# A change to a kernel

A Trainium2 kernel in Tile. Each change is traced through the code before it is run; then its result is given, and at the end why.

## The inputs

From the reference program:

~~~python
D_MODEL = 1024
BATCH = 1
SEQ = 1024
DEPTH = 1
DEC_BATCH = 8
DEC_SEQ = 1
PAST_LEN = 8192
PAGE_SIZE = 128
N_META = 16
D_MIX = D_MODEL
HG_WIDTH = D_MIX // 2
HG_HEAD_DIM = 128
HG_HEADS = HG_WIDTH // HG_HEAD_DIM
HG_CHUNK = 64
SSM_WIDTH = D_MIX - HG_WIDTH
SSM_HEAD_DIM = 64
SSM_HEADS = SSM_WIDTH // SSM_HEAD_DIM
SSM_GROUPS = 2
SSM_STATE = 128
SSM_CHUNK = 128
CONV_WIDTH = 4
CONV_DIM = SSM_WIDTH + 2 * SSM_GROUPS * SSM_STATE
D_FF = 2816
D_IN_PROJ = 4 * HG_WIDTH + SSM_WIDTH + CONV_DIM + SSM_HEADS
SPLITS = (HG_WIDTH, 2 * HG_WIDTH, 3 * HG_WIDTH, 4 * HG_WIDTH,
          4 * HG_WIDTH + SSM_WIDTH, 4 * HG_WIDTH + SSM_WIDTH + CONV_DIM)
EPS = 1e-6
kernel_name = 'hymba_hgrn2_mamba2_macaron_step'
_drawn_inputs = setup_inputs
def setup_inputs(seed: int = 0) -> dict:
    key = jax.random.key(seed)
    ks = jax.random.split(key, 32)
    f32 = jnp.float32
    def nrm(k, shape, scale):
        return scale * jax.random.normal(k, shape, f32)
    L = DEPTH
    dt0 = jnp.exp(jax.random.uniform(ks[20], (L, SSM_HEADS), f32, math.log(1e-3), math.log(1e-1)))
    return {
        'x_prompt': nrm(ks[0], (BATCH, SEQ, D_MODEL), 1.0),
        'x_sample': nrm(ks[1], (DEC_BATCH, DEC_SEQ, D_MODEL), 1.0),
        'state_hgrn': nrm(ks[2], (L, DEC_BATCH, HG_HEADS, HG_HEAD_DIM, HG_HEAD_DIM), 0.3),
        'state_ssm': nrm(ks[3], (L, DEC_BATCH, SSM_HEADS, SSM_HEAD_DIM, SSM_STATE), 0.1),
        'state_conv': nrm(ks[4], (L, DEC_BATCH, CONV_WIDTH - 1, CONV_DIM), 1.0),
        'meta_tokens': nrm(ks[5], (N_META, D_MODEL), 1.0),
        'lb_logits': nrm(ks[6], (L + 1, HG_WIDTH), 0.5),
        'norm_ffn1': 1.0 + nrm(ks[7], (L, D_MODEL), 0.02),
        'w_ffn1_gate': nrm(ks[8], (L, D_MODEL, D_FF), D_MODEL ** -0.5),
        'w_ffn1_up': nrm(ks[9], (L, D_MODEL, D_FF), D_MODEL ** -0.5),
        'w_ffn1_down': nrm(ks[10], (L, D_FF, D_MODEL), D_FF ** -0.5),
        'norm_mix': 1.0 + nrm(ks[11], (L, D_MODEL), 0.02),
        'w_in': nrm(ks[12], (L, D_MODEL, D_IN_PROJ), D_MODEL ** -0.5),
        'hg_norm': 1.0 + nrm(ks[13], (L, HG_WIDTH), 0.02),
        'conv_w': nrm(ks[14], (L, CONV_WIDTH, CONV_DIM), CONV_WIDTH ** -0.5),
        'conv_b': nrm(ks[15], (L, CONV_DIM), 0.01),
        'dt_bias': dt0 + jnp.log(-jnp.expm1(-dt0)),
        'a_log': jnp.log(jax.random.uniform(ks[21], (L, SSM_HEADS), f32, 1.0, 16.0)),
        'd_skip': 1.0 + nrm(ks[16], (L, SSM_HEADS), 0.1),
        'ssm_norm': 1.0 + nrm(ks[17], (L, SSM_WIDTH), 0.02),
        'w_out': nrm(ks[18], (L, D_MIX, D_MODEL), D_MIX ** -0.5),
        'norm_ffn2': 1.0 + nrm(ks[19], (L, D_MODEL), 0.02),
        'w_ffn2_gate': nrm(ks[22], (L, D_MODEL, D_FF), D_MODEL ** -0.5),
        'w_ffn2_up': nrm(ks[23], (L, D_MODEL, D_FF), D_MODEL ** -0.5),
        'w_ffn2_down': nrm(ks[24], (L, D_FF, D_MODEL), D_FF ** -0.5),
        'norm_final': 1.0 + nrm(ks[25], (D_MODEL,), 0.02),
    }
def setup_inputs(seed=0):
    import zlib
    import numpy as np
    out = dict(_drawn_inputs(seed))
    spreads = {}
    factors = {'norm_ffn1': 4.262,
     'hg_norm': 8.0,
     'conv_b': 4.043,
     'ssm_norm': 5.452,
     'norm_ffn2': 8.0,
     'norm_final': 2.804}
    for name, (base, spread) in spreads.items():
        noise = np.random.default_rng([zlib.crc32(name.encode()), seed]).standard_normal(out[name].shape)
        drawn = base * np.exp(spread * noise) if base else spread * noise
        out[name] = __import__('jax').numpy.asarray(drawn.astype(out[name].dtype))
    for name, factor in factors.items():
        out[name] = (out[name] * factor).astype(out[name].dtype)
    return out
~~~

## The kernel

This version passes the check below. Parts that the changes do not touch are left out, as marked.

~~~python
import math
from contextlib import ExitStack
import concourse.bass as bass
import concourse.tile as tile
from concourse import mybir
from concourse.masks import make_identity
from concourse._compat import with_exitstack
F32 = mybir.dt.float32
F32R = mybir.dt.float32r
U8 = mybir.dt.uint8
AF = mybir.ActivationFunctionType
ALU = mybir.AluOpType
PSUM = bass.MemoryType.PSUM
DRAM = bass.MemoryType.DRAM
P = 128
D = 1024
KT = D // P
NM = 16
SEQ = 1024
TP = NM + SEQ
NS = 8
T = TP + NS
DFF = 2816
EPS = 1e-6
Q = T // 4
CHUNKS = [(0, 350), (350, 350), (700, 348)]
TO = T - NM
# ... lines 28 to 37 left out
    def __init__(self, K, tag="s"):
        self.K = K
        self.tag = tag
        self.left = 0
# ... lines 42 to 55 left out
class Core:
    def __init__(self, ctx, tc):
# ... lines 58 to 60 left out
        self.const = ent(tc.tile_pool(name="const", bufs=1))
        self.wsp = ent(tc.tile_pool(name="wsp", bufs=6))
        self.tmp = ent(tc.tile_pool(name="tmp", bufs=2))
        self.sml = ent(tc.tile_pool(name="sml", bufs=2))
        self.mis = ent(tc.tile_pool(name="mis", bufs=4, space=PSUM))
# ... lines 66 to 73 left out
        self.T, self.Q = n, n // 4
# ... lines 75 to 78 left out
        self.turn = 0
# ... lines 80 to 84 left out
        c, ps = self.junk
# ... lines 86 to 90 left out
    def slot(self, tag, w=SW, dt=F32):
        t = self.big.tile([P, SW], dt, tag=tag, name=self.uid(tag), bufs=SLOTS[tag])
        return t[:, :w]
    def t(self, w=CW):
        t = self.tmp.tile([P, 2 * Q], F32, tag="t", name=self.uid("t"), bufs=10)
        return t[:, :w]
    def raw(self, w=512):
        t = self.tmp.tile([P, 512], F32, tag="r", name=self.uid("r"), bufs=8)
        return t[:, :w]
    def psum2(self, i=None):
        assert self.pairs
        if i is None:
            i, self.turn = self.turn, 1 - self.turn
        else:
            self.turn = 1 - i
        return self.acc.tile([P, 2, 512], F32, tag=f"acc{i}", name=self.uid("acc"))
# ... lines 107 to 109 left out
    def psm(self):
        return self.mis.tile([P, 512], F32, tag="mis", name=self.uid("mis"))
# ... lines 112 to 123 left out
    def split_w(self, raw, t=None):
# ... lines 125 to 131 left out
    def mm3(self, ps, whi, wlo, xhi, xlo, first, last, more=False):
        mm = self.nc.tensor.matmul
        mm(ps, whi, xhi, start=first, stop=False, skip_group_check=more)
        mm(ps, whi, xlo, start=False, stop=False, skip_group_check=more)
        mm(ps, wlo, xhi, start=False, stop=last, skip_group_check=more)
    def rstd(self, out, ps, w, after=None):
# ... lines 138 to 145 left out
        nc.scalar.activation(q, ps, AF.Ln, bias=self.eps)
# ... lines 147 to 153 left out
    def __init__(self, K, v, scale):
        self.K, self.v, self.scale = K, v, scale
        self.w = v.shape[1] // 4
    def root(self):
        K, w = self.K, self.w
        nc = K.nc
        ps = K.psm()[:, :w]
# ... lines 161 to 175 left out
        K, w = self.K, self.w
        ps = K.psm()[:, :w]
# ... lines 178 to 180 left out
    def __init__(self, K, h, spread=None):
        self.K, self.h, self.spread = K, h, spread
        self.rt = {}
        self.sq = {}
        self.newton = {}
# ... lines 186 to 190 left out
        K = self.K
# ... lines 192 to 200 left out
        K = self.K
        if not self.spread and q // 2 not in self.rt:
            self.rt[q // 2] = K.t(2 * self.K.Q)
        ps = K.psm()
# ... lines 205 to 212 left out
        K = self.K
        nc = K.nc
        ps = [K.psm()[:, :self.K.Q] for i in range(2)]
# ... lines 216 to 229 left out
    def __init__(self, K):
        self.K = K
        self.t = None
# ... lines 233 to 238 left out
    def lanes(self, n, cs):
        return self.tile().rearrange("p (c n t) -> p n c t", c=2, n=2)[:, n, cs]
def new_x(K):
    K.xhi, K.xlo = ([K.slot("u", T, F32R) for k in range(KT)] for i in range(2))
def plain_x(K, norm, wcol, q):
    cs = slice(q * K.Q, q * K.Q + K.Q)
# ... lines 245 to 253 left out
ORDER = (1, 6, 2, 5, 7, 3, 4)
class Blocks:
    def __init__(self, K, half):
        self.K, self.half = K, half
        self.b, self.op = {}, {}
# ... lines 259 to 276 left out
        hi = self.K.slot("u", self.K.T, F32R)
# ... lines 278 to 280 left out
        hi = self.op[p][0]
        lo = self.K.slot("u", self.K.T, F32R)
        self.op[p] = hi, lo
        self.K.nc.vector.tensor_sub(lo, self.src(p), hi.bitcast(F32))
def proj(K, wh, wl, evac, chunks=CHUNKS):
    for c0, w in chunks:
        ps = K.psum()[:, :w]
# ... lines 288 to 295 left out
    def __init__(self, K, units):
        self.K = K
        self.units = units
        self.done = set()
        self.jobs, self.period, self.n = [], 1, 0
        self.steps = self.run()
    def run(self):
        K = self.K
# ... lines 304 to 328 left out
class Steps:
    def __init__(self):
        self.steps = []
        self.at = {}
        self.behind = {}
    def before(self, i, fn):
        self.at.setdefault(max(i, 0), []).append(fn)
    def after(self, i, fn):
        self.behind.setdefault(i, []).append(fn)
    def add(self, mm, post=None):
        self.steps.append((mm, post))
    def also(self, fn):
        mm, post = self.steps[-1]
        self.steps[-1] = (mm, lambda: (post and post(), fn()))
    def run(self):
        for i, (mm, post) in enumerate(self.steps):
            for fn in self.at.pop(i, ()):
                fn()
            mm()
            if post:
                post()
            for fn in self.behind.pop(i, ()):
                fn()
        assert not self.behind
        for i in sorted(self.at):
            for fn in self.at[i]:
                fn()
class Left:
    def __init__(self, K, srcs, n, apart=()):
        self.K, self.n, self.apart = K, n, apart
        self.srcs = dict(zip((1, 7, 4, 2), srcs))
        self.raw, self.w = {}, {}
    def load(self, p):
        self.raw[p] = self.K.raw(self.n * P)
        self.K.nc.sync.dma_start(self.raw[p].rearrange("p (k c) -> p k c", k=self.n), self.srcs[p])
    def sum_(self, p):
        x, y, op = {5: (7, 4, ALU.add), 6: (5, 1, ALU.subtract), 7: (1, 7, ALU.subtract), 3: (2, 6, ALU.subtract)}[p]
        if p not in self.raw:
            self.raw[p] = (self.K.t if p in self.apart else self.K.raw)(self.n * P)
        self.K.nc.vector.tensor_tensor(self.raw[p], self.raw[x], self.raw[y], op)
    def hi(self, p):
        self.w[p] = self.K.ws()
        self.K.nc.scalar.copy(self.w[p][:, : self.n * P], self.raw[p])
    def lo(self, p):
        w, t = self.n * P, self.w[p]
        self.K.nc.vector.tensor_sub(t[:, 512 : 512 + w], self.raw[p], t[:, :w].bitcast(F32))
    def split(self, p):
        self.hi(p)
        self.lo(p)
# ... lines 378 to 385 stand in the diff
                S.before(s0 + d, lambda p=p, fn=fn: fn(p))
    def plan_at(self, S, s0, uses, at):
        for fn, ds in ((self.load, at[0]), (self.sum_, at[1]), (self.hi, at[2]), (self.lo, at[3])):
            for p, d in ds.items():
                S.before(s0 + d, lambda p=p, fn=fn: fn(p))
    def plan_apart(self, S, s0, uses):
        for p, d in ((7, -10), (4, -9), (1, -9), (2, -7)):
            S.before(s0 + d, lambda p=p: self.load(p))
        for p, d in ((5, -5), (6, -4), (7, -3), (3, -2)):
            S.before(s0 + d, lambda p=p: self.sum_(p))
# ... lines 396 to 398 left out
def product(K, ps, w, op, n, first, last, more=False):
    for k in range(n):
        ks = slice(k * K.Q, k * K.Q + K.Q)
        wh, wl = (w[:, o + k * P : o + k * P + P] for o in (0, 512))
        K.mm3(ps, wh, wl, op[0][:, ks], op[1][:, ks], first and k == 0, last and k == n - 1, more)
class Unit:
    def __init__(self, K, w, ops, n, post):
        self.K, self.w, self.ops, self.n, self.post = K, w, ops, n, post
        self.ps = {}
    def bank(self, p, cs, mis):
        b = {2: 1, 3: 5, 4: 7}.get(p, p)
        if (b, cs) not in self.ps:
# ... lines 411 to 418 left out
    def step(self, S, p, c, cs, mis=False):
        def mm():
            new = p in (1, 6, 5, 7)
            b = self.bank(p, cs, mis)
            product(self.K, b[:, cs.index(c)], self.w[p], self.ops[c][p], self.n, new, True, not new)
        S.add(mm, (lambda: self.post(p, slice(cs[0], cs[-1] + 1), self.bank(p, cs, mis))) if c == cs[-1] else None)
    def both(self, S):
# ... lines 426 to 431 stand in the diff
    if f % 2 != n:
        K.nc.vector.scalar_tensor_tensor(out, g, -1.0, u, ALU.mult, ALU.mult)
    else:
        K.nc.vector.tensor_mul(out, g, u)
def pair(K, S, wg, wu, f, ops, spread, hid, late_r, tight, first=None):
    nc = K.nc
    fs = slice(f * P, f * P + P)
    s0 = len(S.steps)
    tm = {}
    left = Left(K, [wg[:, 0:4, fs], wu[:, 0:4, fs], wu[:, 4:8, fs], wg[:, 4:8, fs]], 4)
    def temp(n, cs):
        if n not in tm:
            tm[n] = halves(K.t(2 * K.Q))
        return tm[n][:, cs]
    def times_r(n, i, cs, src=None):
        t = temp(n, cs)
        nc.vector.tensor_mul(t, t if src is None else src, spread.lanes(i, cs))
        return t
    def post(p, cs, b):
# ... lines 451 to 462 left out
            nc.vector.tensor_add(temp("u1", cs), b, temp("x", cs))
        elif p == 3:
            nc.vector.tensor_add(temp("g1", cs), b, temp("v", cs))
        else:
            nc.vector.tensor_add(temp("u0", cs), b, temp("v", cs))
    def silu(n, cs):
        t = times_r(f"g{n}", n, cs)
        nc.scalar.activation(t, t, AF.Silu)
    def product_(n, cs):
        if "h" not in tm:
            tm["h"] = True
            hid.append(K.slot("s", K.T))
# ... lines 475 to 484 stand in the diff
        if p == 5:
            late[p] = b
        else:
            post(p, cs, b)
            if p == 6:
                post(5, cs, late[5])
    order = first(S, left)
    unit = Unit(K, left.w, [o.op for o in ops], 4, post_first)
    for ps_ in (order[:6], order[6:]):
# ... lines 494 to 496 left out
    cs = slice(0, 2)
    for i, fn, *args in ((0, silu, 0, cs), (1, silu, 1, cs), (3, product_, 0, cs), (5, product_, 1, cs)):
        S.before(s0 + late_r + i, lambda fn=fn, args=args: fn(*args))
class Plain:
    def __init__(self, K, w, ops, spread, hid, keep):
        self.K, self.w, self.ops, self.spread, self.hid, self.keep = K, w, ops, spread, hid, keep
        self.g = [None, None]
        self.u = [None, None]
# ... lines 505 to 515 left out
    def add(self, S):
        K = self.K
        left = {1: (1, 7, 0), 12: (1, 7, 1), 2: (2, 4, 0), 3: (2, 4, 1)}
        for c, order in enumerate(((1, 2, 12, 3), (1, 12, 2, 3))):
            ps = {}
            for p in order:
                n = left[p][2]
                for i in range(2):
                    def mm(p=p, i=i, n=n, c=c, ps=ps):
                        if p in (1, 12):
                            ps[i, n] = (K.psm() if self.keep and c == 1 and n == 1 else K.psum())[:, : K.Q]
                        product(K, ps[i, n], self.w.w[left[p][i]], self.ops[c].op[p], 4, p in (1, 12), p in (2, 3))
                    def post(i=i, n=n, c=c, ps=ps):
                        if i == 0:
                            K.nc.scalar.copy(self.place(self.g, n)[:, c], ps[i, n])
                        else:
                            K.nc.vector.tensor_copy(self.place(self.u, n)[:, c], ps[i, n])
                    S.add(mm, post if p in (2, 3) else None)
    def late(self, S, at):
        nc = self.K.nc
        cs = slice(0, 2)
        def silu(n):
            g = self.g[n]
            nc.vector.tensor_mul(g, g, self.spread.lanes(n, cs))
            nc.scalar.activation(g, g, AF.Silu)
        def times(n):
            out = halves(self.box()[:, n * 2 * self.K.Q : n * 2 * self.K.Q + 2 * self.K.Q])
# ... lines 543 to 549 stand in the diff
        self.K, self.ops, self.p, self.tags = K, ops, p, tags
        self.w = 2 * K.Q
        self.op, self.box = {}, {}
    def part(self, t, a):
        return t[:, a * self.w : a * self.w + self.w]
    def move(self, back):
        if not back:
            self.d = self.K.dram.tile([P, 2, self.w], F32, name=self.K.uid("keep"))
        for i, t in enumerate(self.ops[1].op[self.p]):
            x, y = self.part(t, 0).bitcast(F32), self.d[:, i]
            self.K.nc.sync.dma_start(*((x, y) if back else (y, x)))
# ... lines 561 to 568 left out
    def jobs(self, S, at, parts=1):
        K = self.K
        nc = K.nc
        n = self.w // parts
        at = iter(at)
        for i in range(parts):
            cs = slice(i * n, i * n + n)
            b = {}
            def temp(p, b=b):
                box, o = ("ab", p in (7, 4)) if parts == 1 else ("ab" if p in (5, 7) else "cd", p in (7, 4))
                if parts == 1 and p == 6:
                    box, o = "c", 0
                if box not in b:
                    b[box] = K.t(n) if box == "c" else K.t(2 * n) if parts > 1 else K.slot("s", 2 * n)
                return b[box][:, o * n : o * n + n]
# ... lines 584 to 586 left out
            def sub(p, x, y, temp=temp):
# ... lines 588 to 593 left out
            todo = (
                (join, 5, 0, 0), (join, 7, 0, 1), (sub, 5, 7, 5), (join, 6, 1, 1), (sub, 7, 6, 7), (sub, 6, 6, 5), (cast, 7), (low, 7),
                (cast, 6), (join, 4, 1, 0), (low, 6), (sub, 4, 4, 6), (cast, 5), (low, 5), (cast, 4), (low, 4),
            )
            for (fn, *args), d in zip(todo, at):
                S.before(d, lambda fn=fn, args=args: fn(*args))
    def right(self, m):
        if m in self.op:
            return self.op[m]
# ... lines 603 to 612 stand in the diff
    def sums(self, i):
        x, y = (l.raw[self.sub.p] for l in self.lefts)
        sub, add = self.K.nc.vector.tensor_sub, self.K.nc.vector.tensor_add
        h0, h1 = slice(0, 2 * P), slice(2 * P, 4 * P)
        if i == 0:
            self.r = self.K.t(512)
            sub(self.r[:, h0], x[:, h0], y[:, h0])
            add(y[:, h0], y[:, h0], y[:, h1])
        elif i == 1:
            sub(self.r[:, h1], y[:, h0], x[:, h0])
        else:
            sub(x[:, h1], x[:, h1], self.r[:, h1])
    def src(self, i):
        x, y = (l.raw[self.sub.p] for l in self.lefts)
        return {0: x, 1: self.r, 2: y, 3: x[:, 2 * P :]}[i]
    def hi(self, i):
        src = self.src(i)
        self.w[i] = self.K.ws()
        self.K.nc.scalar.copy(self.w[i][:, : src.shape[1]], src)
    def lo(self, i):
        src, t = self.src(i), self.w[i]
        w = src.shape[1]
        self.K.nc.vector.tensor_sub(t[:, 512 : 512 + w], src, t[:, :w].bitcast(F32))
# ... lines 636 to 642 stand in the diff
        for k in range(2):
            ks = slice(k * K.Q, k * K.Q + K.Q)
            wh, wl = (self.w[t][:, d + o + k * P : d + o + k * P + P] for d in (0, 512))
            K.mm3(self.ps[b], wh, wl, x[0][:, ks], x[1][:, ks], m == b and k == 0, k == 1, m != b)
# ... lines 647 to 860 stand in the diff
    def __init__(self, K):
        self.K = K
        self.d = {p: K.dram.tile([P, 2, FP, self.K.Q], F32, name=K.uid("hd")) for p in ORDER}
    def plan(self, S, i, block, sums, stores, adds=None):
        K = self.K
        b = {}
        def val(p):
            return b[p] if p in b else block({1: 0, 12: 1, 2: 2, 3: 3}[p])
        def sum_(p, x, y, out):
            t = K.t(2 * K.Q) if out is None else val(out)
# ... lines 871 to 874 left out
        def add(p, x):
            K.nc.gpsimd.dma_start(self.d[p][:, :, i, :], halves(val(x)), accum_op=ALU.add)
        if adds is None:
            todo = ((5, 1, 12, None), (7, 3, 12, 12), (6, 7, 1, 1), (4, 6, 2, 2))
            put = ((1,), (5,), (3,), (2,), (7,), (6,), (4,))
        else:
            todo = ((5, 1, 12, None), (6, 3, 5, 1))
            put = ((1,), (5,), (3,), (2,), (7, 3), (6,), (4, 6))
            for at, args in zip(adds, ((7, 12), (4, 2))):
                S.before(at, lambda args=args: add(*args))
        for at, args in zip(sums, todo):
            S.before(at, lambda args=args: sum_(*args))
        for at, args in zip(stores, put):
            S.before(at, lambda args=args: store(*args))
    def boxes(self, hid):
        w = 2 * self.K.Q
# ... lines 891 to 898 stand in the diff
        def load(g, c):
            i, n = GROUPS[g]
            op[c][g] = K.slot("u", n * self.K.Q, F32R), K.slot("u", n * self.K.Q, F32R)
            K.nc.sync.dma_start(op[c][g][1].bitcast(F32), self.d[p][:, c, i : i + n].rearrange("p n t -> p (n t)"))
        def hi(g, c):
            hi, lo = op[c][g]
            K.nc.scalar.copy(hi, lo.bitcast(F32))
        def lo(g, c):
            hi, lo = op[c][g]
# ... lines 908 to 913 left out
def down(K, S, wdv, hidden, src, h, after, spread):
    nc = K.nc
    s0 = len(S.steps)
    hs = []
    sums, w = {}, {}
# ... lines 919 to 934 left out
    def finish(i, o, n, cs, last=True):
# ... lines 936 to 938 left out
        def add():
            nc.vector.tensor_add(t, t, rest[o, n][:, cs])
# ... lines 941 to 943 left out
        for d, fn in zip(DELAY, (scale, add, norm if last and then else lambda: None)):
            S.before(i + d, fn)
    def pieces(p, j, g, b, tag, late=0):
        i0, n = GROUPS[g]
        raw = {}
# ... lines 949 to 968 left out
        box = []
# ... lines 970 to 998 left out
    for a, p in enumerate(DORDER):
# ... lines 1000 to 1014 left out
                        def mm(p=p, j=j, g=g, c=c, op=op, box=box):
                            if not box:
                                box.append(K.psum2()[:, :, :K.Q])
                            matmuls(p, j, g, c, op, box[0][:, c])
                        S.add(mm, (lambda p=p, j=j, box=box, b=b: post(p, j, slice(0, 2), box[0], b + 6 * j + 5)) if (g, c) == (2, 1) else None)
        else:
# ... lines 1021 to 1025 left out
            for c in range(2):
                for j in range(KT // 2):
                    box = []
                    for g in range(3):
                        def mm(p=p, j=j, g=g, c=c, op=op, box=box):
                            if not box:
                                box.append((K.psum() if c or j else K.psm())[:, :K.Q])
                            matmuls(p, j, g, c, op, box[0])
                        S.add(mm, (lambda p=p, j=j, c=c, b=b, box=box: post(p, j, slice(c, c + 1), box[0][:, None], b + 12 * c + 3 * j + 2)) if g == 2 else None)
def ffn(K, wg, wu, wd, ops, spread, src, first, after, late_r, at, at4, div2, plain=False):
    NF = DFF // P
    wgv = wg.rearrange("(k p) c -> p k c", p=P)
    wuv = wu.rearrange("(k p) c -> p k c", p=P)
    wdv = wd.rearrange("(f p) c -> p f c", p=P)
    E = mybir.EngineType
    with K.tc.manual_schedule(engines={E.PE, E.DVE, E.Activation, E.SP}):
        S = Steps()
        S.before(32 if plain else 14, lambda: K.banks(2))
        hidden = Hidden(K)
        if plain:
            hid = [[], []]
            lefts = [Left(K, [w[:, k : k + 4, f * P : f * P + P] for w, k in ((wgv, 0), (wuv, 0), (wuv, 4), (wgv, 4))], 4) for f in range(2)]
            first(S, *lefts)
            for f in range(2):
                p = Plain(K, lefts[f], ops, spread, hid[f], f == 1)
# ... lines 1051 to 1077 stand in the diff
                e.append(len(S.steps))
            hidden.jobs(S, i, hid, *([late_r + 2, e[1]] if i == 0 else e))
        h = []
        down(K, S, wdv, hidden, src, h, after, spread)
# ... lines 1082 to 1086 left out
    K.ident = cst.tile([P, P], F32, name="ident")
    make_identity(nc, K.ident)
    K.ones = {}
    for n in (1, D):
        K.ones[n] = cst.tile([P, P], F32, name=f"ones{n}")
        nc.vector.memset(K.ones[n], 1.0 / n)
    K.eps = cst.tile([P, 1], F32, name="eps")
    nc.vector.memset(K.eps, EPS)
    K.lna = cst.tile([P, 1], F32, name="lna")
# ... lines 1096 to 1107 left out
    first = K.const.tile([P, 8], F32, name="col1")
    K.col = K.const.tile([P, n - 8], F32, name="col")
    K.pc = {name: K.col[:, o - 8 : o - 8 + r] for name, (o, r) in off.items()}
# ... lines 1111 to 1113 left out
        ps = K.psm()
# ... lines 1115 to 1120 left out
    K.st, K.st0 = K.pack(), K.pack("u")
    K.tri = cst.tile([P, P], F32, name="tri")
    nc.gpsimd.affine_select(K.tri, K.ones[1], pattern=[[1, P]], compare_op=ALU.is_ge, fill=0.0, base=0, channel_multiplier=-1)
    K.mid = cst.tile([P, 32], U8, name="mid")
    for r in range(0, P, 32):
        nc.gpsimd.tensor_copy(K.mid[r : r + 32], K.ident[r : r + 32, r : r + 32])
    K.mask = {}
# ... lines 1128 to 1131 left out
        on = K.ones[1][:, :64].rearrange("p (b i) -> p b i", i=m)
        nc.gpsimd.affine_select(fv, on, pattern=[[-2 * m, nb], [0, m]], compare_op=ALU.is_ge, fill=0.0, base=0, channel_multiplier=1)
# ... lines 1134 to 1137 left out
        K.mask[m] = u
# ... lines 1139 to 1146 left out
    K.lb = cst.tile([P, 4], F32, name="lb")
    K.oml = cst.tile([P, 4], F32, name="oml")
    nc.vector.tensor_mul(K.lb, e[:, 0:4], e[:, 8:12])
    nc.vector.tensor_scalar(K.oml, K.lb, -1.0, 1.0, ALU.mult, ALU.add)
    K.dtb = K.st.tile([P, 8])
    nc.sync.dma_start(K.dtb, a["dt_bias"].to_broadcast([P, 8]))
    K.an = K.st.tile([P, 8])
# ... lines 1154 to 1156 left out
    K.dcol = K.st.tile([P, 4])
    for hf in range(2):
        nc.sync.dma_start(K.dcol[64 * hf : 64 * hf + 64, :], a["d_skip"].rearrange("l (j f) -> f l j", f=2)[hf].to_broadcast([64, 4]))
    K.sel16 = cst.tile([16, 8], F32, name="sel16")
# ... lines 1161 to 1166 left out
        self.K, self.wcol, self.ops, self.spread = K, wcol, ops, spread
        self.a = a
        self.raw = {}
        self.x = {}
        self.tiles = [(2 * Q * c + t0, min(P, 2 * Q - t0)) for c in range(2) for t0 in range(0, 2 * Q, P)]
# ... lines 1172 to 1186 left out
        K = self.K
        t0, n = self.tiles[i]
        m = 4 if n == P else 8
        ps = {}
# ... lines 1191 to 1215 left out
        K = self.K
        nc = K.nc
        ps = K.psm()
# ... lines 1219 to 1233 left out
    def block(self, b, q):
        o = self.ops[q // 2]
        p = {(0, 0): 1, (0, 1): 7, (1, 0): 2, (1, 1): 3}[b, q % 2]
        if p not in o.b:
            o.new(p)
        return o.b[p].rearrange("p (k t) -> p k t", k=4)
# ... lines 1240 to 1245 left out
        self.K.nc.scalar.activation(self.x[i], self.x[i], AF.Square, accum_out=self.st[:n, 0, i : i + 1])
# ... lines 1247 to 1255 left out
        K = self.K
# ... lines 1257 to 1261 left out
        K = self.K
        ps = K.psm()[:, :Q]
# ... lines 1264 to 1290 left out
        ps = K.psum()
# ... lines 1292 to 1297 left out
    ps = K.psm()
# ... lines 1299 to 1303 left out
    K.xs = []
# ... lines 1305 to 1307 left out
        left = [3]
# ... lines 1309 to 1327 left out
    proj_first(K, [unit(k) for k in range(3)])
# ... lines 1329 to 1342 left out
    ps = K.psm()
# ... lines 1344 to 1347 left out
        return (K.st if name in ("dt", "dta", "cum", "wdec", "ecl") else K.st0).tile([P, 80])
    K.dt = small("dt")
# ... lines 1350 to 1372 left out
    K.da = da
# ... lines 1374 to 1378 left out
    K.cum = small("cum")
# ... lines 1380 to 1382 left out
    last = small("last")
    nc.vector.tensor_copy(last[:, 0:72], pc_[:, 128:200])
    K.wdec = small("wdec")
# ... lines 1386 to 1389 left out
    K.ecl = small("ecl")
# ... lines 1391 to 1395 left out
    K.cumd = K.dram.tile([72, P], F32, name="cumd")
# ... lines 1397 to 1410 left out
        cs = slice(t0, t0 + n)
# ... lines 1412 to 1441 left out
        cs = slice(t0, t0 + n)
# ... lines 1443 to 1448 left out
        py = K.psm()
# ... lines 1450 to 1455 left out
        ps = K.psm()
# ... lines 1457 to 1487 left out
    K.y = xs
# ... lines 1489 to 1493 left out
    K.dT = K.st.tile([8, 16])
# ... lines 1495 to 1571 left out
        ps, cs = rms.part(i)
# ... lines 1573 to 1579 left out
def hgrn_unit(K, a, hd, x, u, later=None):
# ... lines 1581 to 1584 left out
    first = NM if x == "g" else 0
# ... lines 1586 to 1589 left out
        nc.scalar.activation(k, src, AF.Sigmoid, scale=-1.0)
# ... lines 1591 to 1613 left out
        return K.sml.tile([r, w], F32, tag=tag, name=K.uid(tag), bufs=1)
# ... lines 1615 to 1617 left out
    p8 = small("p8", 16, 16)
# ... lines 1619 to 1636 left out
    ps = K.psm()
# ... lines 1638 to 1644 left out
    for i, src in enumerate((q, f, kg)):
# ... lines 1646 to 1662 left out
    ps = K.psm()
# ... lines 1664 to 1668 left out
    def diagonal(ps=ps):
# ... lines 1670 to 1676 left out
        ps = K.psm()
# ... lines 1678 to 1694 left out
            def copy(m=m, nb=nb, ps=ps):
                pvm = pd.rearrange("p c (b s i) -> p c b s i", s=2, i=m)[:, :, :, 1]
                nc.vector.copy_predicated(pvm, K.mask[m].rearrange("p (b i) -> p b i", i=m)[:, None].broadcast_to([P, 8, nb, m]), ps[:, :P].rearrange("p (c b i) -> p c b i", c=8, i=m))
                if m == 16:
                    for r in range(0, P, 32):
                        nc.scalar.copy(pv[r : r + 32, :, r : r + 32], pd[r : r + 32])
# ... lines 1701 to 1713 left out
        fn = fp.tile([P, n])
        last = nc.vector.tensor_mul(fn, fv[:, :, 0], fv[:, :, 1])
# ... lines 1716 to 1825 left out
    def __init__(self, K, o, h, nf, t0, bank):
        self.K, self.o, self.h, self.nf, self.t0, self.bank = K, o, h, nf, t0, bank
# ... lines 1828 to 1850 left out
    def __init__(self, K, o, h, nf, t0, n):
        self.K, self.o, self.h, self.nf, self.t0, self.n = K, o, h, nf, t0, n
        self.tiles = [(t0 + c, min(P, n - c)) for c in range(0, n, P)]
# ... lines 1854 to 1919 left out
    def before(S, i, *fns):
        for fn in fns:
            S.before(i, (lambda fn=fn: fn[0](*fn[1:])))
# ... lines 1923 to 2225 left out
~~~

## The check

Each version is built for the chip and then run in the instruction-level simulator with its race detector on. The run must end, and the outputs must be finite and agree with the reference within bounds. A version can fail by a data race, a semaphore race, a deadlock, NaN or inf, wrong values, a read of memory that it has not written, or a refusal by the build. The simulator fills memory that was never written with NaN and refuses most reads of bytes that still belong to an earlier tile. Tile gives a tile its slot at its first write; tiles of one tag take their slots in the order in which the code first writes them, while other ready work may be reordered; a deadlock over slots is found when the kernel is built. The race detector takes semaphore waits and drains, with what follows from them, as order. Queue order serves between TensorE's matmuls and transposes, except in the row-tile case below; on another engine it does not order a compute instruction's write after an earlier compute instruction's read, whatever the distance. It also counts as data races, when nothing orders them, two engines on one PSUM bank and 32-partition quadrant, reads included; two matmuls from different row tiles of one tiling mode into one bank and quadrant; and two Pool instructions in which different Q7 cores both read or both write the same 16 partitions, the cores being counted from each operand's start partition. A wait on an engine's compute instruction covers its earlier compute instructions. Most reads of SBUF or PSUM bytes last written under another tensor's name are refused, padding included.

## Change 1, to the kernel above

~~~diff
--- before.py
+++ after.py
@@ -378,8 +378,8 @@
     def plan(self, S, s0, late, sums):
         for ps, ds, fn in (
             ((1, 7, 4, 2), (-11, -11, -10, -10), self.load),
-            (ORDER, [2 * i - 4 + late for i in range(7)], self.hi),
-            (ORDER, [2 * i - 3 + late for i in range(7)], self.lo),
+            (CORDER, [2 * i - 4 + late for i in range(7)], self.hi),
+            (CORDER, [2 * i - 3 + late for i in range(7)], self.lo),
             ((5, 6, 7, 3), [d + sums for d in (-7, -7, -6, -5)], self.sum_),
         ):
             for p, d in zip(ps, ds):
@@ -426,6 +426,8 @@
         for p in ORDER:
             for c in range(2):
                 self.step(S, p, c, (0, 1))
+CORDER = (1, 5, 6, 3, 7, 2, 4)
+PLATE = (9, "silu", 1), (12, "out", 1), (13, "silu", 0), (15, "out", 0)
 def halves(t):
     return t.rearrange("p (c t) -> p c t", c=2)
 def gated(K, f, n, out, g, u):
@@ -475,10 +477,28 @@
         gated(K, f, n, halves(hid[0][:, n * 2 * K.Q : n * 2 * K.Q + 2 * K.Q])[:, cs], temp(f"g{n}", cs), temp(f"u{n}", cs))
     if not first:
         left.plan(S, s0, int(tight), 5 * int(tight))
-        Unit(K, left.w, [o.op for o in ops], 4, post).both(S)
+        bank = {}
+        def bank_(p):
+            n = "c" if p in (5, 3, 2) else "a"
+            if n not in bank:
+                bank[n] = K.psum2()[:, :, : K.Q]
+            return bank[n]
+        def post_chain(p):
+            cs, b = slice(0, 2), bank_(p)
+            if p in (1, 5, 6, 4):
+                nc.scalar.copy(temp({1: "g0", 5: "u1", 6: "g1", 4: "u0"}[p], cs), b)
+            else:
+                t = temp({3: "g1", 7: "u1", 2: "g0"}[p], cs)
+                nc.vector.tensor_add(t, b, t)
+        for p in CORDER:
+            for c in range(2):
+                def mm(p=p, c=c):
+                    new = p in (1, 5, 2)
+                    product(K, bank_(p)[:, c], left.w[p], ops[c].op[p], 4, new, True, not new)
+                S.add(mm, (lambda p=p: post_chain(p)) if c == 1 else None)
         cs = slice(0, 2)
-        for i, fn, *args in ((0, silu, 1, cs), (3, product_, 0, cs), (4, product_, 1, cs)):
-            S.before(s0 + 12 + i, lambda fn=fn, args=args: fn(*args))
+        for i, fn, *args in PLATE:
+            S.before(s0 + i, lambda fn=fn, args=args: {"silu": silu, "out": product_}[fn](*args, cs))
         return
     late = {}
     def post_first(p, cs, b):
@@ -543,7 +563,6 @@
             gated(self.K, int(self.keep), n, out, self.g[n], self.u[n])
         for i, fn, n in ((0, silu, 0), (1, silu, 1), (3, times, 0), (5, times, 1)):
             S.before(at + i, lambda fn=fn, n=n: fn(n))
-SUB = (1, 6, 2, 7, 5, 3, 4)
 FP = DFF // P // 2
 class SubBlocks:
     def __init__(self, K, ops, p, tags):
@@ -603,10 +622,10 @@
         a, c = {1: (0, 0), 2: (1, 0), 3: (1, 1)}[m]
         return tuple(self.part(t, a) for t in self.ops[c].op[self.p])
 class Third:
-    def __init__(self, K, lefts, sub):
-        self.K, self.lefts, self.sub = K, lefts, sub
+    def __init__(self, K, lefts, sub, target):
+        self.K, self.lefts, self.sub, self.target = K, lefts, sub, target
         self.w, self.ps = {}, {}
-    def plan(self, S, s0, at=((10, 11, 14), (11, 12, 14, 16), (12, 13, 15, 17))):
+    def plan(self, S, s0, at):
         for fn, at in zip((self.sums, self.hi, self.lo), at):
             for i, d in enumerate(at):
                 S.before(s0 + d, lambda fn=fn, i=i: fn(i))
@@ -636,7 +655,7 @@
     def mm(self, m):
         K = self.K
         t, o = {1: (0, 0), 2: (0, 256), 7: (1, 0), 6: (1, 256), 5: (2, 0), 4: (2, 256), 3: (3, 0)}[m]
-        b = {2: 1, 3: 5, 4: 7}.get(m, m)
+        b = {6: 1, 5: 1, 3: 1, 4: 7}.get(m, m)
         if b not in self.ps:
             self.ps[b] = K.psm()[:, : K.Q]
         x = self.sub.right(m)
@@ -647,214 +666,146 @@
     def post(self, m):
         K = self.K
         nc, ps = K.nc, self.ps
-        if m == 1:
-            self.v = halves(K.t(2 * K.Q))
-            nc.scalar.copy(self.v[:, 0], ps[1])
+        def add(f, c, x):
+            t = self.target(f)[:, c]
+            nc.vector.tensor_add(t, x, t)
+        if m in (1, 2):
+            add(0, 0, ps[m])
         elif m == 6:
-            nc.vector.tensor_add(self.v[:, 0], ps[6], self.v[:, 0])
-        elif m == 2:
-            q = K.slot("s", 4 * K.Q)
-            self.q = [halves(q[:, f * 2 * K.Q : f * 2 * K.Q + 2 * K.Q]) for f in range(2)]
-            nc.scalar.copy(self.q[0][:, 0], ps[1])
+            self.v = K.t(K.Q)
+            nc.scalar.copy(self.v, ps[1])
+        elif m == 7:
+            add(1, 1, ps[7])
         elif m == 5:
-            nc.vector.tensor_add(self.v[:, 1], ps[5], self.v[:, 0])
-            nc.vector.tensor_add(self.q[1][:, 1], ps[7], self.v[:, 1])
+            add(1, 1, ps[1])
+        elif m == 4:
+            add(1, 0, ps[7])
+            add(1, 0, self.v)
         elif m == 3:
-            nc.vector.tensor_add(self.q[0][:, 1], ps[5], self.v[:, 0])
-        elif m == 4:
-            nc.vector.tensor_add(self.q[1][:, 0], ps[7], self.v[:, 0])
-def two_pairs(K, S, wg, wu, i, ops, spread, hids, sub, before):
-    nc = K.nc
-    s0 = len(S.steps) - (0 if before else 2)
-    tm = [{}, {}]
-    lefts = []
-    last = i == FP - 1
-    uses = {1: 0, 6: 4, 2: 6, 5: 8, 7: 10, 4: 14}, {1: 12, 6: 14, 5: 18, 7: 20, 2: 22, 4: 24} if last else {1: 12, 6: 16, 2: 18, 5: 20, 7: 22, 4: 26}
-    if last:
-        uses[0][4] = 16
-    for n in range(2):
-        fs = slice((2 * i + n) * P, (2 * i + n) * P + P)
-        lefts.append(Left(K, [wg[:, 0:4, fs], wu[:, 0:4, fs], wu[:, 4:8, fs], wg[:, 4:8, fs]], 4, (3,) if n == 0 else ()))
-        lefts[n].plan_apart(S, s0 + 12 * n, {p: d - 12 * n for p, d in uses[n].items()})
-    third = Third(K, lefts, sub)
-    third.plan(S, s0)
-    banks = [{}, {}]
-    def bank(f, p, c):
-        d = banks[f]
-        if p in (7, 4):
-            if c not in d:
-                d[c] = K.psm()[:, : K.Q]
-            return d[c]
-        n = {1: "a", 2: "a", 6: "b", 5: "c"}[p]
-        if n not in d:
-            if n == "a":
-                d["pair"] = K.turn
-            d[n] = K.psum2(d["pair"] if n == "a" else 1 - d["pair"])[:, :, : K.Q]
-        return d[n] if c is None else d[n][:, c]
-    def temp(f, n):
-        if n not in tm[f]:
-            tm[f][n] = halves(K.t(2 * K.Q))
-        return tm[f][n]
-    def times_r(n, t, src=None):
-        nc.vector.tensor_mul(t, t if src is None else src, spread.lanes(n, slice(0, 2)))
-    def silu(t):
-        nc.scalar.activation(t, t, AF.Silu)
-    def out(f, n):
-        if not hids[f]:
-            hids[f].append(K.slot("s", K.T))
-        gated(K, f, n, halves(hids[f][0][:, n * 2 * K.Q : n * 2 * K.Q + 2 * K.Q]), temp(f, f"g{n}"), temp(f, ("v", "u1")[n]))
-    def post(f, p, c):
-        if p == 1:
-            nc.scalar.copy(temp(f, "v"), bank(f, p, None))
-        elif p == 6:
-            nc.vector.tensor_add(temp(f, "v"), bank(f, p, None), temp(f, "v"))
-        elif p == 2:
-            times_r(0, temp(f, "g0"), bank(f, p, None))
-            silu(temp(f, "g0"))
-        elif p == 5:
-            nc.vector.tensor_add(temp(f, "g1"), bank(f, p, None), temp(f, "v"))
-        elif p == 7:
-            nc.vector.tensor_add(temp(f, "u1")[:, c], bank(f, p, c), temp(f, "g1")[:, c])
-        elif p == 4:
-            nc.vector.tensor_add(temp(f, "v")[:, c], bank(f, p, c), temp(f, "v")[:, c])
-    def steps(f, p):
-        for c in range(2):
-            def mm(c=c):
-                new = p in (1, 6, 5, 7)
-                product(K, bank(f, p, c), lefts[f].w[p], ops[c].op[p], 4, new, True, not new)
-            S.add(mm, (lambda c=c: post(f, p, c)) if c == 1 or p in (7, 4) else None)
-            j = len(S.steps) - 1 - s0 - 14
-            if 0 <= j < len(SUB):
-                S.also(lambda j=j: (third.mm(SUB[j]), third.post(SUB[j])))
-    todo = {d: (f, p) for f in range(2) for p, d in uses[f].items()}
-    for d in sorted(todo)[: 12 if last else 11]:
-        if d == 4 and before:
-            before()
-        steps(*todo[d])
-    def g1(f):
-        nc.vector.tensor_add(temp(f, "g1"), third.q[f], temp(f, "g1"))
-    for d, fn, *args in (
-        (uses[0][4] + 2, out, 0, 0),
-        (22, g1, 0),
-        (23, lambda: (times_r(1, temp(0, "g1")), silu(temp(0, "g1")))),
-        (25, out, 0, 1),
-        (26, g1, 1),
-        (28, lambda: (times_r(1, temp(1, "g1")), silu(temp(1, "g1")))),
-        (29, out, 1, 0),
-        (31, out, 1, 1),
-    ):
-        S.before(s0 + d, lambda fn=fn, args=args: fn(*args))
-    return s0, None if last else lambda: steps(1, 4)
-def quads(K, S, wg, wu, i, ops, spread, subs, before):
+            add(0, 1, ps[1])
+def chain(K, S, wg, wu, i, ops, spread, subs, divs):
     nc = K.nc
     w = 2 * K.Q
-    last = i == FP - 1
-    s0 = len(S.steps) + (2 if before else 0)
-    uses = {1: -2 if before else 0, 6: 2, 2: 4, 5: 6, 7: 8}, {1: 10, 6: 12, 2: 14, 5: 16, 7: 18}
+    s0 = len(S.steps)
+    par = PAR[len(divs)]
+    order = [p for p in (1, 5, 6, 3, 7, 4) if p not in divs]
     lefts = []
     for n in range(2):
         fs = slice((2 * i + n) * P, (2 * i + n) * P + P)
         lefts.append(Left(K, [wg[:, 0:4, fs], wu[:, 0:4, fs], wu[:, 4:8, fs], wg[:, 4:8, fs]], 4, APART if n == 0 else ()))
-        lefts[n].plan_at(S, s0, uses[n], PAR["left"][n])
-    at = {p: PAR["sub"][p] for p in (4, 3)}
-    div = {p: Third(K, lefts, subs[p]) for p in (4, 3)}
-    for p in (4, 3):
-        div[p].plan(S, s0, PAR["div"][p])
-        for m, d in zip(SUB, at[p]):
-            S.after(s0 + d, lambda p=p, m=m: (div[p].mm(m), div[p].post(m)))
+        lefts[n].plan_at(S, s0, None, par["left"][n])
     tm = [{}, {}]
+    def tile_(f, n):
+        if n not in tm[f]:
+            tm[f][n] = K.t(w)
+        return tm[f][n]
+    def temp(f, n):
+        return halves(tile_(f, n))
+    div = {}
+    for p, n in ((2, "g0"), (3, "g1"), (4, "u0")):
+        if p in divs:
+            div[p] = Third(K, lefts, subs[p], lambda f, n=n: temp(f, n))
+            div[p].plan(S, s0, par["div"][p])
+            for m, d in zip(SUB, par["sub"][p]):
+                S.after(s0 + d, lambda p=p, m=m: (div[p].mm(m), div[p].post(m)))
     banks = [{}, {}]
-    def bank(f, p, c):
+    def bank(f, p):
         d = banks[f]
-        if p == 7:
-            if c not in d:
-                d[c] = K.psm()[:, : K.Q]
-            return d[c]
-        n = {1: "a", 2: "a", 6: "b", 5: "c"}[p]
+        n = "c" if p in (5, 3) else "a"
         if n not in d:
-            if n == "a":
-                d["pair"] = K.turn
-            d[n] = K.psum2(d["pair"] if n == "a" else 1 - d["pair"])[:, :, : K.Q]
-        return d[n] if c is None else d[n][:, c]
-    def temp(f, n):
-        if n not in tm[f]:
-            tm[f][n] = halves(K.t(2 * K.Q))
-        return tm[f][n]
-    def times_r(n, t, src=None):
-        nc.vector.tensor_mul(t, t if src is None else src, spread.lanes(n, slice(0, 2)))
-    def post(f, p, c):
+            d[n] = K.psum2()[:, :, : K.Q]
+        return d[n]
+    def times_r(n, t):
+        nc.vector.tensor_mul(t, t, spread.lanes(n, slice(0, 2)))
+        nc.scalar.activation(t, t, AF.Silu)
+    def post(f, p):
+        b = bank(f, p)
         if p == 1:
-            nc.scalar.copy(temp(f, "v"), bank(f, p, None))
+            nc.scalar.copy(temp(f, "g0"), b)
+        elif p == 5:
+            nc.scalar.copy(temp(f, "u1"), b)
+        elif p == 6 and 3 in divs:
+            nc.vector.tensor_add(temp(f, "g1"), b, temp(f, "u1"))
         elif p == 6:
-            nc.vector.tensor_add(temp(f, "v"), bank(f, p, None), temp(f, "v"))
-        elif p == 2:
-            times_r(0, temp(f, "g"), bank(f, p, None))
-            nc.scalar.activation(temp(f, "g"), temp(f, "g"), AF.Silu)
-        elif p == 5:
-            nc.vector.tensor_add(temp(f, "x"), bank(f, p, None), temp(f, "v"))
+            nc.scalar.copy(temp(f, "g1"), b)
+        elif p == 3:
+            nc.vector.tensor_add(temp(f, "g1"), b, temp(f, "g1"))
+        elif p == 7:
+            nc.vector.tensor_add(temp(f, "u1"), b, temp(f, "u1"))
+            if 4 in divs:
+                nc.scalar.copy(temp(f, "u0"), b)
         else:
-            nc.vector.tensor_add(temp(f, "u")[:, c], bank(f, p, c), temp(f, "x")[:, c])
-            nc.vector.tensor_add(temp(f, "v")[:, c], bank(f, p, c), temp(f, "v")[:, c])
+            nc.scalar.copy(temp(f, "u0"), b)
     def steps(f, p):
         for c in range(2):
             def mm(c=c):
-                product(K, bank(f, p, c), lefts[f].w[p], ops[c].op[p], 4, p != 2, True, p == 2)
-            S.add(mm, (lambda c=c: post(f, p, c)) if c == 1 or p == 7 else None)
+                new = p in (1, 5)
+                product(K, bank(f, p)[:, c], lefts[f].w[p], ops[c].op[p], 4, new, True, not new)
+            S.add(mm, (lambda: post(f, p)) if c == 1 else None)
     for f in range(2):
-        for p in (1, 6, 2, 5, 7):
-            if (f, p) == (0, 6) and before:
-                before()
+        for p in order:
             steps(f, p)
-    def first(f):
-        q = div[4].q[f]
-        nc.vector.tensor_add(q, q, temp(f, "v"))
-    def second(f):
-        q = div[3].q[f]
-        nc.vector.tensor_add(q, q, temp(f, "x"))
-    def silu():
+    def out(f, n):
+        t = temp(f, "g%d" % n)
+        gated(K, f, n, t, t, temp(f, "u%d" % n))
+    for n in range(2):
         for f in range(2):
-            times_r(1, div[3].q[f])
-        for f in range(2):
-            nc.scalar.activation(div[3].q[f], div[3].q[f], AF.Silu)
-    def out(f, n):
-        q = div[(4, 3)[n]].q[f]
-        gated(K, f, n, q, q, temp(f, "gu"[n]))
-    fns = [
-        lambda: first(0), lambda: first(1), lambda: out(0, 0), lambda: out(1, 0),
-        lambda: second(0), lambda: second(1), silu, lambda: out(0, 1), lambda: out(1, 1),
-    ]
-    for d, fn in zip(PAR["late"], fns):
-        S.before(s0 + d, fn)
-    def block(n):
-        return div[(4, 3)[n % 2]].q[n // 2].rearrange("p c t -> p (c t)")
-    return block, s0
+            S.before(s0 + par["silu"][n][f], lambda n=n, f=f: times_r(n, temp(f, "g%d" % n)))
+            S.before(s0 + par["out"][n][f], lambda n=n, f=f: out(f, n))
+    return lambda n: tile_(n // 2, "g%d" % (n % 2)), s0, par["hid"]
 AT4 = (66, 66, 66, 67, 68, 69, 70, 71, 71, 72, 72, 74, 74, 75, 110, 111, 82, 85, 86, 87, 88, 91, 90, 91, 91, 92, 95, 93, 96, 99, 112, 113)
 AT4B = tuple(d - 4 for d in AT4)
+SUB = (1, 2, 6, 7, 5, 4, 3)
 APART = (3,)
 PAR = {
-    "left": (
-        (
-            {7: -12, 4: -8, 1: -8, 2: -10},
-            {5: -5, 6: -4, 7: -3, 3: -2},
-            {1: -4, 6: -2, 2: -1, 5: -1, 7: 3},
-            {1: -4, 6: -1, 2: 0, 5: 0, 7: 6},
+    1: {
+        "left": (
+            (
+                {7: -12, 4: -12, 1: -11, 2: -10},
+                {5: -6, 6: -5, 7: -4, 3: -3},
+                {1: -3, 5: -1, 6: 1, 3: 3, 7: 5, 4: 7},
+                {1: -2, 5: 0, 6: 2, 3: 4, 7: 6, 4: 8},
+            ),
+            (
+                {7: -2, 4: -2, 1: -1, 2: 0},
+                {5: 4, 6: 5, 7: 7, 3: 6},
+                {1: 8, 5: 10, 6: 12, 3: 14, 7: 16, 4: 18},
+                {1: 9, 5: 11, 6: 13, 3: 15, 7: 17, 4: 19},
+            ),
         ),
-        (
-            {7: -4, 4: 3, 1: 1, 2: 3},
-            {5: 5, 6: 6, 7: 12, 3: 8},
-            {1: 6, 6: 9, 2: 10, 5: 11, 7: 14},
-            {1: 7, 6: 9, 2: 10, 5: 14, 7: 15},
+        "sub": {2: (10, 11, 12, 14, 15, 16, 17)},
+        "div": {2: ((7, 7, 8), (7, 8, 8, 9), (8, 9, 9, 10))},
+        "silu": ((18, 18), (8, 20)),
+        "out": ((19, 25), (11, 23)),
+        "hid": ((26, 28, 30, 32), (20, 27, 24, 26, 29, 31, 33)),
+    },
+    2: {
+        "left": (
+            (
+                {7: -12, 4: -12, 1: -11, 2: -10},
+                {5: -6, 6: -5, 7: -4, 3: -3},
+                {1: -3, 5: -1, 6: 1, 3: 3, 7: 5},
+                {1: -2, 5: 0, 6: 2, 3: 4, 7: 6},
+            ),
+            (
+                {7: -3, 4: -3, 1: -2, 2: -2},
+                {5: 2, 6: 3, 7: 5, 3: 4},
+                {1: 6, 5: 8, 6: 10, 3: 12, 7: 14},
+                {1: 7, 5: 9, 6: 11, 3: 13, 7: 15},
+            ),
         ),
-    ),
-    "sub": {4: (9, 11, 11, 11, 13, 14, 16), 3: (17, 18, 19, 20, 21, 22, 23)},
-    "div": {4: ((5, 6, 9), (6, 7, 9, 11), (7, 8, 9, 12)), 3: ((13, 14, 17), (13, 15, 15, 18), (14, 16, 17, 19))},
-    "late": (17, 22, 19, 22, 25, 25, 26, 29, 28),
-    "hid": ((31, 34, 34, 35), (21, 31, 30, 26, 34, 35, 35)),
+        "sub": {2: (8, 9, 10, 12, 13, 14, 15), 4: (16, 17, 18, 20, 21, 22, 23)},
+        "div": {2: ((5, 5, 6), (5, 6, 6, 7), (6, 7, 7, 8)), 4: ((13, 13, 14), (13, 14, 14, 15), (14, 15, 15, 16))},
+        "silu": ((16, 17), (8, 18)),
+        "out": ((24, 25), (11, 21)),
+        "hid": ((26, 28, 30, 32), (25, 27, 22, 26, 29, 31, 33)),
+    },
 }
 DORDER = (1, 5, 6, 7, 3, 4, 2)
 LAST = {7: ((1, 1),), 3: ((0, 1),), 4: ((1, 0),)}
 DELAY = 2, 3, 5
 EARLY = 101
+BACK = 4
 GROUPS = [(0, 4), (4, 4), (8, 3)]
 SIGN = {5: -1, 4: -1, 2: -1}
 class Hidden:
@@ -891,8 +842,6 @@
         return lambda n: hid[n // 2][0][:, n % 2 * w : n % 2 * w + w]
     def jobs(self, S, i, hid, e0, e1):
         self.plan(S, i, self.boxes(hid), (e0 + 10, e1 + 5, e1 + 8, e1 + 11), (e0 + 2, e0 + 12, e1 + 3, e1 + 2, e1 + 7, e1 + 10, e1 + 13))
-    def jobs_apart(self, S, i, hid, s0):
-        self.plan(S, i, self.boxes(hid), [s0 + d for d in (26, 32, 36, 39)], [s0 + d for d in (19, 28, 32, 31, 34, 38, 41)])
     def load(self, S, p, at):
         K = self.K
         op = [{}, {}]
@@ -1051,27 +1000,18 @@
                 p.add(S)
                 p.late(S, late_r + 6 * f)
             hidden.jobs(S, 0, hid, late_r + 2, late_r + 10)
-        subs = {3: SubBlocks(K, ops, 3, "ssu"), 4: SubBlocks(K, ops, 4, "sss")}
-        sub = subs[3]
-        sub.jobs(S, at)
-        if div2 < FP - 1:
-            subs[4].jobs(S, at4, 2)
-            S.before(at4[0], lambda: subs[4].move(False))
-        before = None
+        subs = {2: SubBlocks(K, ops, 2, "ssu"), 4: SubBlocks(K, ops, 4, "sss")}
+        subs[2].jobs(S, at)
+        subs[4].jobs(S, at4, 2)
+        S.before(at4[0], lambda: subs[4].move(False))
         for i in range(int(plain), NF // 2):
+            if i > 1:
+                if i == FP - 1:
+                    S.before(len(S.steps) + BACK, lambda: subs[4].move(True))
+                block, s0, (sums, stores) = chain(K, S, wgv, wuv, i, ops, spread, subs, (2, 4) if div2 <= i < FP - 1 else (2,))
+                hidden.plan(S, i, block, [s0 + d for d in sums], [s0 + d for d in stores])
+                continue
             hid, e = [], []
-            if i > 1:
-                if div2 <= i < FP - 1:
-                    block, s0 = quads(K, S, wgv, wuv, i, ops, spread, subs, before)
-                    before = None
-                    hidden.plan(S, i, block, *[[s0 + d for d in ds] for ds in PAR["hid"]])
-                    continue
-                if div2 < i:
-                    S.before(len(S.steps) + 1, lambda: subs[4].move(True))
-                hid = [[], []]
-                s0, before = two_pairs(K, S, wgv, wuv, i, ops, spread, hid, sub, before)
-                hidden.jobs_apart(S, i, hid, s0)
-                continue
             for f in (2 * i, 2 * i + 1):
                 hid.append([])
                 pair(K, S, wgv, wuv, f, ops, spread, hid[-1], late_r, f == (2 if plain else 1), first if f == 0 else None)
~~~

### Trace

1. Hunks in order.
 - `plan`: hi and lo follow CORDER instead of ORDER.
 - New constants `CORDER` and `PLATE`.
 - `pair`: two accumulator pairs, "a" and "c", from `psum2`.
 - `SUB` moves and changes order.
 - `Third`: takes a target, has a new bank map and new posts, and `self.v` is now one `K.t(K.Q)`.
 - `two_pairs` and `quads` are replaced by `chain`.
 - `PAR` becomes two timetables for tags "r" (8 slots), "t" (10) and the w tiles (6).
 - `BACK` is added and `jobs_apart` removed.
 - `ffn`: the first `SubBlocks` is for product 2, and the move back comes at step 4 of the last chain.

2. Are the sums in `pair` right? Bank a takes 1, 6, 7, 4 and bank c takes 5, 3, then 2 afresh.
 - p=1: g0=P1. p=5: u1=P5.
 - p=6: a=P1+P6, copied to g1. p=3: c=P5+P3, so g1=P1+P6+P5+P3.
 - p=7: a=P1+P6+P7, so u1 gets that plus P5.
 - p=2 restarts c, so g0=P1+P2. p=4 makes u0=P1+P6+P7+P4, where operand 4 is already negated by `(sub, 4, 4, 6)`.
 These are the four Winograd outputs. Each of the two columns has its own 2 KiB bank, so no start flag clears a neighbour's bits. The start of p=2 is written after the read that follows p=3, and Tile tracks that hazard.

3. Weights in `pair`, tight case: `sum_(5)` at -2, hi(5) at -1, lo(5) at 0, and the product at step 2. `sum_(3)` at 0 precedes hi(3) at 3. Non-tight, operand 5 is summed at -7 and cast at -2. This closes. Whether activation operand 5 exists at the first chained pair's step 2 is decided in lines left out.

4. `Third` banks: 1, 6, 5, 3 share ps[1], 7 and 4 share ps[7], and 2 is alone.
 - m=1 and m=2 add P1 and P2 into target (0,0).
 - m=6 copies P1+P6 to v.
 - m=7 adds P7 into (1,1), and m=5 adds P1+P6+P5 there.
 - m=4 adds P7+P4 and then v into (1,0). m=3 adds the whole of ps[1] into (0,1).
 The algebra holds. Three "mis" tiles are live at most, out of 4 slots. The targets exist in time: f=1's g0 is written at step 13 and first needed after 14.

5. Does `Third.plan` keep the raw data until both splits are done? For product 2 in `PAR[1]` the times are sums (7, 7, 8), hi (7, 8, 8, 9), lo (8, 9, 9, 10). `plan` registers all sums, then all hi, then all lo, and `Steps.run` calls one index's functions in registration order. Before step 8 the order is therefore sums(2), hi(1), hi(2), lo(0). sums(2) does `sub(x[:, h1], x[:, h1], self.r[:, h1])`, while lo(0) reads all of x because `src(0)` is x. hi(0) was taken at 7 from the old A12, and lo(0) now holds S4 minus hi(A12). The stored pair thus represents S4, so m=2 yields about S4·B21 instead of A12·B21. The removed quads had lo(0) at 7 and sums(2) at 9. The triples in `PAR[2]`, (5,5,6)/(6,..) and (13,13,14)/(14,..), do the same. This gives finite wrong values if the kernel gets to run.

6. Slots of tag "r": `K.raw` has `bufs=8`. First the last steps before the chain (2,), relative to s0.
 - f=0 loads 7, 4, 1, 2 and writes 5 and 6. Its 3 goes to "t" by `APART`.
 - Its lo times are 1 at -2, 5 at 0, 6 at 2, 7 at 6, 4 at 8. raw[2] lives until lo(3) of `Third`, at 10.
 - f=1 loads 7 and 4 at -2, 1 at -1, 2 at 0.

7. Count at step 4. f=0 holds {7, 4, 2}. f=1 holds {1, 7, 4, 2} and adds 5, which makes 8: full. At step 5 `sum_(6)` finds 6 not in `self.raw` and takes another `K.raw`, which makes 9. Which holder can go first?
 - f=0's 7 goes after `lo(7)` at 6, its 4 after `lo(4)` at 8, its 2 after the lo at 10.
 - f=1's 1 goes after `lo(1)` at 9, its 5 after lo at 11, its 7 and 4 at 17 and 19, its 2 with `Third`'s lo(2) at 9.
 Every one of these releases ends with a VectorE subtract issued after this `sum_(6)`, itself a VectorE `tensor_tensor`. The block is under `manual_schedule(engines={E.PE, E.DVE, ...})`, which by its name holds VectorE to code order. The sum then waits for a slot that only a later instruction on its own queue frees.

8. The second timetable: f=0 has lo(6) at 2, holding {7, 4, 2} after it. f=1 loads by -2 and sums 5 at 2, which makes 8. `sum_(6)` at 3 makes 9, and the next release is lo(7) at 6. It has the same shape.

9. Did the removed code need nine? In quads f=1 loads 4 and 2 at 3 and sums 5 at 5, while f=0 keeps 7 and 4: 7 live. At 6 f=0's 7 is freed first, leaving 7. At 12 the count is 8. The old timetable therefore fits in eight, and the ninth tile is new here.

10. Tag "t" in the chain: at step 27 the live tiles are four g blocks, the next raw[3], the next g0 and u1, and the sum tile 5, which is 8. In the second chain the two half-width job boxes live then bring it to 10, which fits.

11. Outputs and the move back: silu (18,18) follows the last sub product at 17, out n=0 for f=1 at 25 follows u0 at 23, and store 2 at 26 follows that. The last sub product of operand 4, at s0+23, falls after step 3 of the next chain. `move(True)` runs before its step 4, and the first full use of operand 4 is at step 10. This closes.

12. Weighing. Two faults stand: nine raw tiles in eight slots with every release behind the waiter on VectorE, and lo(0) taken after x[h1] is overwritten. The first is met while the build assigns slots, so it comes before any value. It rests on VectorE keeping code order under the manual schedule, whose body is not printed. If the scheduler let lo(7) pass the blocked sum, wrong values would follow instead. The forecast is a deadlock over slots of tag "r" at build, with wrong values as second choice.

Verdict before the run: it deadlocks (chance of passing: 4 in 100).

### Result

The version deadlocked.

~~~text
DeadlockException: Deadlock detected!
Tile p8_1479_12063 (needed by I-12064, InstMemset from kernel.py::1559) is waiting for a slot of tag 'p8' of pool 'sml' (bufs=1); all of that tag's slots are held by p8_1327_10960.
Tile r_216_1553 (needed by I-1554, InstTensorTensor from kernel.py::368) is waiting for a slot of tag 'r' of pool 'tmp' (bufs=8); all of that tag's slots are held by r_183_1251, r_184_1253, r_189_1289, r_202_1431, r_203_1433, r_205_1451, r_207_1470, r_214_1536.
If the tiles on a line above must be live at the same time, raise bufs= for their tag or give some of them another tag.
  line 2162, in kernel: with _tile.TileContext(nc) as tc:
~~~

## Trying a fix

Steps 6 and 7 found it: `r_216_1553` is f=1's `sum_(6)` at step 5 of `PAR[1]`; its eight holders, `r_183_1251` to `r_214_1536`, are f=0's 7, 4, 2 and f=1's 7, 4, 1, 2, 5. The `p8` line is likely a consequence. Steps 8 and 5 name the same slip in `PAR[2]` and the early `sums(2)`.

~~~diff
--- before.py
+++ after.py
@@ -693,5 +693,5 @@
     for n in range(2):
         fs = slice((2 * i + n) * P, (2 * i + n) * P + P)
-        lefts.append(Left(K, [wg[:, 0:4, fs], wu[:, 0:4, fs], wu[:, 4:8, fs], wg[:, 4:8, fs]], 4, APART if n == 0 else ()))
+        lefts.append(Left(K, [wg[:, 0:4, fs], wu[:, 0:4, fs], wu[:, 4:8, fs], wg[:, 4:8, fs]], 4, APART))
         lefts[n].plan_at(S, s0, None, par["left"][n])
     tm = [{}, {}]
@@ -769,5 +769,5 @@
             (
                 {7: -2, 4: -2, 1: -1, 2: 0},
-                {5: 4, 6: 5, 7: 7, 3: 6},
+                {5: 4, 6: 6, 7: 7, 3: 6},
                 {1: 8, 5: 10, 6: 12, 3: 14, 7: 16, 4: 18},
                 {1: 9, 5: 11, 6: 13, 3: 15, 7: 17, 4: 19},
@@ -775,5 +775,5 @@
         ),
         "sub": {2: (10, 11, 12, 14, 15, 16, 17)},
-        "div": {2: ((7, 7, 8), (7, 8, 8, 9), (8, 9, 9, 10))},
+        "div": {2: ((7, 7, 9), (7, 8, 8, 9), (8, 9, 9, 10))},
         "silu": ((18, 18), (8, 20)),
         "out": ((19, 25), (11, 23)),
@@ -785,6 +785,6 @@
                 {7: -12, 4: -12, 1: -11, 2: -10},
                 {5: -6, 6: -5, 7: -4, 3: -3},
-                {1: -3, 5: -1, 6: 1, 3: 3, 7: 5},
-                {1: -2, 5: 0, 6: 2, 3: 4, 7: 6},
+                {1: -3, 5: -1, 6: 1, 3: 3, 7: 2},
+                {1: -2, 5: 0, 6: 2, 3: 4, 7: 3},
             ),
             (
@@ -796,5 +796,5 @@
         ),
         "sub": {2: (8, 9, 10, 12, 13, 14, 15), 4: (16, 17, 18, 20, 21, 22, 23)},
-        "div": {2: ((5, 5, 6), (5, 6, 6, 7), (6, 7, 7, 8)), 4: ((13, 13, 14), (13, 14, 14, 15), (14, 15, 15, 16))},
+        "div": {2: ((5, 5, 7), (5, 6, 6, 7), (6, 7, 7, 8)), 4: ((13, 13, 15), (13, 14, 14, 15), (14, 15, 15, 16))},
         "silu": ((16, 17), (8, 18)),
         "out": ((24, 25), (11, 21)),
~~~

In both timetables f=0's `lo(7)` now precedes f=1's `sum_(6)`, which takes the eighth "r" slot; f=1's 3 goes to "t". `sums(2)` now follows `lo(0)` and precedes `hi(3)`. The new risk is tag "t": with the job boxes it reaches ten of ten at step 7 of the second chain, and again at step 6 of a `PAR[2]` chain. The w tiles wait only on TensorE work already able to run. Left-out users of "t" and the callers' timings remain unseen. Chance of passing: 72 in 100.

The patched version produced NaN or inf.

~~~text
NonfiniteError: hd_2_109 has 33536 nan elements, 33.33333333333333%
~~~

### A second try, on top of the first

The first fault is gone: the run is past slot assignment, and a store that it hid comes too late. `hd_2_109` holds 33536 NaN, which is 128 x 262, one column's block of one pair; a third means three blocks, so the read is of `GROUPS` entry (8, 3), likely product 1 of the last pair, loaded before its store. In the removed `two_pairs` the last pair ended at s0+26 and `jobs_apart` stored product 1 at s0+19, 7 steps before `down` starts counting, and product 5 at s0+28, 2 after. A `PAR[1]` chain ends at s0+24 and stores them at 20 and 27: 4 before and 3 after. The load steps in `down` are left out and were likely kept. A repair must restore both distances; product 1 cannot be ready at 17, so the last chain needs three steps of padding.

~~~diff
--- before.py
+++ after.py
@@ -1011,4 +1011,7 @@
                 block, s0, (sums, stores) = chain(K, S, wgv, wuv, i, ops, spread, subs, (2, 4) if div2 <= i < FP - 1 else (2,))
                 hidden.plan(S, i, block, [s0 + d for d in sums], [s0 + d for d in stores])
+                if i == FP - 1:
+                    for pad in range(3):
+                        S.add(lambda: None)
                 continue
             hid, e = [], []
~~~

With `down` starting at s0+27, the last pair's stores fall at -7, 0, -3, -1, 2, 4 and 6 in the order of `put`, none later than the removed -7, 2, 6, 5, 8, 12 and 15. The empty steps issue no instruction and only move `down`'s early loads later against the chain, which eases tags "r" and "u". The risk is a value error elsewhere that the NaN hid, or a left-out step count that is not relative to `down`'s start. Chance of passing: 77 in 100.

The patched version passed the check.

The run confirms that with both patches the slots suffice and `hd_2_109` is finite; it was not run on a chip. The patches cure the faults and keep the chain. They give up closeness of `down`'s early work to the last chain. The load steps were guessed at: "must restore both distances" and "needs three steps" are unproven, and which product `hd_2_109` belongs to rests on naming lines that are left out. The `PAR[2]` and `sums(2)` edits, and three steps rather than fewer, were not tested alone.

## Why change 1 failed

The rule, as the check states it, is that a tile gets its slot at its first write, in code order within a tag. The body of `manual_schedule` is not printed, but the deadlock agrees with VectorE being held to code order under it, and then a VectorE sum cannot wait for a slot that only later VectorE instructions free. f=1's `sum_(6)` was such a sum, the ninth tile for eight slots. The removed `quads` table loaded f=1's 4 and 2 only at step 3.

The runs showed a second fault. A load written before the store of its bytes has nothing to wait for, and the simulator fills memory that was never written with NaN. Counted from its own `s0`, the removed last pair ended two steps later and stored product 1 one step earlier, which likely kept that store ahead of the load in `down`. The load's step is not printed, but later starting steps for `down` removed the NaN.

On a chip. The build stops while the instructions are being ordered, so no program exists and nothing reaches a chip.

The trace in hindsight. The forecast was right. Step 7 decided it, and step 8's second table gives the same count. Both rested on VectorE keeping code order, which step 7 read from the name `manual_schedule`; the deadlock bears that out.

One reason in step 2 is misplaced: `(sub, 4, 4, 6)` stands in `SubBlocks.jobs` and forms the sub-operands of `Third`, not the `ops[c].op[4]` that `pair` uses, which comes from `Blocks` lines left out. That `pair` needs no sign change for product 4 is seen from the old `tensor_add` into `u0`.

Step 9 miscounts the removed `quads` table. The count reaches 8 at step 8, where f=1's `sum_(3)` joins f=0's 4 and f=1's 7, 1, 4, 2, 5 and 6, and the next chain's load of 7 at that step asks for a ninth. At step 12 it is 7. So a ninth claim was not new. The old one was a load on the sync queue, which can wait while VectorE goes on to `lo(6)` at step 9; the new one is a VectorE sum in front of every release.

Step 5's fault is real by the code, but was not run alone: `lo(0)` reads x after `sums(2)` has overwritten `x[:, h1]`. The patched version has (7, 7, 9), (5, 5, 7) and (13, 13, 15), which put `sums(2)` one step after `lo(0)` at 8, 6 and 14.

Step 11 compared the stores with the values they read, but not with the loads in `down`, whose start had moved; the first try met that gap as NaN. The patched version passed with f=1's 3 in tag `t` as well, so its ten slots suffice. Step 3 left activation operand 5 to unprinted lines.

To carry over. When a timetable of loads, sums and splits is rewritten, count the live tiles of each tag at every first write, with both halves of the chain and the next chain's early loads included. Where the tiles exceed the slots, check that some holder can be released without an instruction that stands behind the waiter on an engine kept in code order. Check too that no in-place sum overwrites bytes between the two halves of a hi/lo split that reads them, and that each store still precedes the loads of its bytes when the length of the last stage changes.
